# A change to a kernel

A Trainium2 kernel in raw Bass. Each change is traced through the code before it is run; then its result is given, and at the end why.

## The inputs

From the reference program:

~~~python
D_MODEL = 1024
BATCH = 1
SEQ = 512
DEPTH = 1
N_Q_HEADS = 8
N_KV_HEADS = 2
HEAD_DIM = 64
ATTN_WIDTH = N_Q_HEADS * HEAD_DIM
WINDOW = 128
BLOCK = 128
CONV_WIDTH = D_MODEL - ATTN_WIDTH
CONV_K = 3
QKV_COLS = (N_Q_HEADS + 2 * N_KV_HEADS) * HEAD_DIM
IN_COLS = QKV_COLS + 3 * CONV_WIDTH
N_EXPERTS = 32
TOP_K = 4
D_FF = D_MODEL
SWIGLU_ALPHA = 1.702
SWIGLU_LIMIT = 7.0
MOE_BLOCK = 128
EPS = 1e-5
kernel_name = "hymba_conv_swa_sink_alibi_moe"
_drawn_inputs = setup_inputs
def setup_inputs(seed: int = 0) -> dict:
    key = jax.random.key(seed)
    ks = jax.random.split(key, 16)
    f32 = jnp.float32
    nrm = lambda k, shape, scale: jax.random.normal(k, shape, f32) * scale
    return {
        'x': nrm(ks[0], (BATCH, SEQ, D_MODEL), 1.0),
        'g_mix': 1.0 + nrm(ks[1], (DEPTH, D_MODEL), 0.02),
        'w_in': nrm(ks[2], (DEPTH, D_MODEL, IN_COLS), D_MODEL ** -0.5),
        'conv_w': nrm(ks[3], (DEPTH, CONV_K, CONV_WIDTH), CONV_K ** -0.5),
        'sinks': nrm(ks[4], (DEPTH, N_Q_HEADS), 0.5),
        'g_attn_out': 1.0 + nrm(ks[5], (DEPTH, ATTN_WIDTH), 0.02),
        'g_conv_out': 1.0 + nrm(ks[6], (DEPTH, CONV_WIDTH), 0.02),
        'w_out': nrm(ks[7], (DEPTH, D_MODEL, D_MODEL), D_MODEL ** -0.5),
        'g_ffn': 1.0 + nrm(ks[8], (DEPTH, D_MODEL), 0.02),
        'w_router': nrm(ks[9], (DEPTH, D_MODEL, N_EXPERTS), D_MODEL ** -0.5),
        'b_router': nrm(ks[10], (DEPTH, N_EXPERTS), 0.01),
        'w1': nrm(ks[11], (DEPTH, N_EXPERTS, D_MODEL, 2 * D_FF), D_MODEL ** -0.5),
        'b1': nrm(ks[12], (DEPTH, N_EXPERTS, 2 * D_FF), 0.02),
        'w2': nrm(ks[13], (DEPTH, N_EXPERTS, D_FF, D_MODEL), D_FF ** -0.5),
        'b2': nrm(ks[14], (DEPTH, N_EXPERTS, D_MODEL), 0.02),
        'g_final': 1.0 + nrm(ks[15], (D_MODEL,), 0.02),
    }
def setup_inputs(seed=0):
    import zlib
    import numpy as np
    out = dict(_drawn_inputs(seed))
    spreads = {}
    factors = {'b1': 6.77, 'b2': 7.859, 'g_final': 2.865}
    for name, (base, spread) in spreads.items():
        noise = np.random.default_rng([zlib.crc32(name.encode()), seed]).standard_normal(out[name].shape)
        drawn = base * np.exp(spread * noise) if base else spread * noise
        out[name] = __import__('jax').numpy.asarray(drawn.astype(out[name].dtype))
    for name, factor in factors.items():
        out[name] = (out[name] * factor).astype(out[name].dtype)
    return out
~~~

## The kernel

This version passes the check below. Parts that the changes do not touch are left out, as marked.

~~~python
from contextlib import ExitStack
import concourse.bass as bass
from concourse import mybir
F32 = mybir.dt.float32
BF16 = mybir.dt.bfloat16
I32 = mybir.dt.int32
U32 = mybir.dt.uint32
ALU = mybir.AluOpType
ACT = mybir.ActivationFunctionType
AX_X = mybir.AxisListType.X
P = 128
D = 1024
SEQ = 512
TB = SEQ // P
KT = D // P
HEADS, KV_HEADS, HD = 8, 2, 64
GRP = HEADS // KV_HEADS
AW = HEADS * HD
CW = D - AW
CT = CW // P
CONV_K = 3
QKV = (HEADS + 2 * KV_HEADS) * HD
CONV_COLS = 3 * CW
E = 32
TOPK = 4
FF = 1024
STEPS = 4
FC = FF // STEPS
FK = FC // P
ALPHA = 1.702
LIMIT = 7.0
EPS = 1e-5
NEG = -1e30
UNUSED = 1 << 20
ROWS = SEQ * TOPK
LIST_BLOCKS = SEQ // P
MAX_OVERFLOW = ROWS // (P + 1)
OVF_ROWS = 16
def head_place(h):
    return (h % 2) * (HEADS // 2) + h // 2
def place_head(at):
    return (at % (HEADS // 2)) * 2 + at // (HEADS // 2)
def layer_kernel(nc, x, g_mix, w_in, conv_w, sinks, g_attn_out, g_conv_out, w_out,
                 g_ffn, w_router, b_router, w1, b1, w2, b2, g_final, out):
    ctx = ExitStack()
    with ctx:
        def sb(name, shape, dt=F32):
            return ctx.enter_context(nc.sbuf_tensor(name, shape, dt))
        def sem(name):
            return ctx.enter_context(nc.semaphore(name))
        h2_dram = nc.dram_tensor("h2_rows", (SEQ, D), F32).ap()
        list_dram = nc.dram_tensor("slot_list", (SEQ * E, 2), I32).ap()
        y_dram = nc.dram_tensor("expert_rows", (ROWS, D), F32).ap()
        ovf_dram = nc.dram_tensor("overflow_table", (OVF_ROWS, 4), I32).ap()
        X = sb("X", [P, TB, D])
        gain_a = sb("gain_a", [P, D])
        gain_ffn = sb("gain_ffn", [P, D])
        gain_attn = sb("gain_attn", [P, AW])
        ring1 = sb("ring1", [P, STEPS * KT * 2 * FC])
        ring2 = sb("ring2", [P, STEPS * FK * D])
        xnT = sb("xnT", [P, KT, SEQ])
        normed = sb("normed", [P, 2, D])
        scores = sb("scores", [P, HEADS, 2 * P])
        probsT = sb("probsT", [P, HEADS, 2, P])
        qT = sb("qT", [P, HEADS // 2, SEQ])
        kT = sb("kT", [P, KV_HEADS, SEQ])
        v_sb = sb("v_sb", [P, TB, P])
        c_gate = sb("c_gate", [P, SEQ])
        u_pad = sb("u_pad", [P, SEQ + CONV_K - 1])
        conv_y = sb("conv_y", [P, SEQ])
        convT = sb("convT", [P, CT, SEQ])
        attn_o = sb("attn_o", [P, AW])
        conv_junk = c_gate
        bias_split = sb("bias_split", [3 * E, 2 * FF + D], BF16)
        expert_sel = sb("expert_sel", [3 * E, E], BF16)
        bias_sel = sb("bias_sel", [3 * E, 2, P], BF16)
# ... lines 77 to 110 left out
        cur_slot = sb("cur_slot", [P, 2, 2], I32)
# ... lines 112 to 118 left out
        ps = ctx.enter_context(nc.psum_tensor("ps", [P, 8, 512], F32))
# ... lines 120 to 125 left out
        ring1_v = ring1[:, :].rearrange("p (s k h c) -> p s k h c", s=STEPS, k=KT, h=2)
        ring2_v = ring2[:, :].rearrange("p (s k n) -> p s k n", s=STEPS, k=FK)
        list_fill = slots[:, :, :, :].rearrange("p b e w -> p (b e w)")
        conv_sq = normed[:, :, :].rearrange("p a (c t) -> p (a c) t", c=2)
        attnT = qT
        picked = attn_o[:, 0:TOPK * E].rearrange("p (k e) -> p k e", k=TOPK)
        gathered = scores[:, :, :].rearrange("p (b c) s -> p b (c s)", b=2)
        blockT = probsT[:, :, :, :].rearrange("p (b c) k s -> p b (c k) s", b=2)
        gated_y = normed
        step_v = xnT[:, :, :].rearrange("p k t -> p (k t)")
        glu_c = step_v[:, 0:2 * FC].rearrange("p (b c) -> p b c", b=2)
# ... lines 137 to 142 left out
        X_SUM, X_STD, X_R, O_SUM, O_STD, O_R, C_STD, H_SUM, H_STD, H_R, F_SUM, F_STD, F_R = range(0, 13 * TB, TB)
        B_H, B_Y, B_T, B_X = 0, 2, 4, 5
# ... lines 145 to 149 left out
        w1_in = [sem(f"w1_in{j}") for j in range(STEPS)]
# ... lines 151 to 159 left out
        convproj_done, c_ready, conv_read = sem("convproj_done"), sem("c_ready"), sem("conv_read")
        convy_ready, sq_ready, convT_ready = sem("convy_ready"), sem("sq_ready"), sem("convT_ready")
        probs_turned, pT_act, pT_dve = sem("probs_turned"), sem("pT_act"), sem("pT_dve")
        pv_done, o_ready, ostd_ready, on_ready = sem("pv_done"), sem("o_ready"), sem("ostd_ready"), sem("on_ready")
# ... lines 164 to 172 left out
        list_filled, list_written, slots_in, tok_ready = sem("list_filled"), sem("list_written"), sem("slots_in"), sem("tok_ready")
        cur_copied, cur_ready = sem("cur_copied"), sem("cur_ready")
        rows_in = [sem(f"rows_in{b}") for b in range(2)]
        rows_cleared = sem("rows_cleared")
        rows_turned, blockT_a, blockT_b = sem("rows_turned"), sem("blockT_a"), sem("blockT_b")
        w1_done, h_read, glu_ready, lin_ready, sig_ready = sem("w1_done"), sem("h_read"), sem("glu_ready"), sem("lin_ready"), sem("sig_ready")
        prod_ready, actv_ready, act_turned, actT_ready = sem("prod_ready"), sem("actv_ready"), sem("act_turned"), sem("actT_ready")
        w2_done, y_ready = sem("w2_done"), sem("y_ready")
        y_out = [sem(f"y_out{b}") for b in range(2)]
        rows_ovf, y_ovf = sem("rows_ovf"), sem("y_ovf")
        all_scattered = sem("all_scattered")
        yrow_in = [sem(f"yrow_in{t}") for t in range(TB)]
        sum_ready, fstd_ready, fin_ready, out_written = sem("sum_ready"), sem("fstd_ready"), sem("fin_ready"), sem("out_written")
        dve_final, act_final = sem("dve_final"), sem("act_final")
        block = ctx.enter_context(nc.Block())
        def expert_blocks(eng, run):
            run(0, 0)
            run(1, 1)
            with eng.Fori(2, E - 2, 2) as i:
                run(i, 0)
                run(i + 1, 1)
            run(E - 2, 0)
            run(E - 1, 1)
        def overflow_blocks(eng, run):
            eng.wait_ge(ovf_in, 16)
            n_ovf = eng.value_load(ovf_row[0:1, 2:3], min_val=0, max_val=MAX_OVERFLOW)
            with eng.Fori(0, MAX_OVERFLOW) as o:
                with eng.If(n_ovf > o):
                    run(o, o + E)
        @block.sync
        def _(sp):
# ... lines 204 to 236 left out
            def load_w1(j, e):
                src = w1[0, e].rearrange("(k p) (h c) -> p k h c", p=P, h=2)
                for h in range(2):
                    sp.dma_start(ring1_v[:, j, :, h, :], src[:, :, h, j * FC:(j + 1) * FC]).then_inc(w1_in[j], 16)
            def load_w2(j, e):
                src = w2[0, e].rearrange("(s k p) n -> p s k n", p=P, k=FK)
                sp.dma_start(ring2_v[:, j, :, :], src[:, j, :, :]).then_inc(w2_in[j], 16)
            def load(i, _parity):
                for j in range(STEPS):
                    if isinstance(i, int) and i == 0:
                        if j == 0:
                            sp.wait_ge(convproj_done, CT)
                        if j == STEPS - 1:
                            sp.wait_ge(scores_read, TB)
                            sp.wait_ge(biases_ready, 2)
                        load_w1(j, i)
                        continue
                    sp.wait_ge(w1_done, (i - 1) * STEPS + j + 1)
                    load_w1(j, i)
                    sp.wait_ge(w2_done, (i - 1) * STEPS + j + 1)
                    load_w2(j, i)
                if isinstance(i, int) and i == 0:
# ... lines 259 to 262 left out
            def load_overflow(o, i):
                e = sp.value_load(ovf_row[0:1, bass.ds(o * 4, 1)], min_val=0, max_val=E - 1)
                for j in range(STEPS):
                    sp.wait_ge(w1_done, (i - 1) * STEPS + j + 1)
                    load_w1(j, e)
                    sp.wait_ge(w2_done, (i - 1) * STEPS + j + 1)
                    load_w2(j, e)
            overflow_blocks(sp, load_overflow)
# ... lines 271 to 279 left out
        def _(pe):
            mm = pe.matmul
            def turn_rows(src, bank):
                for k in range(KT):
                    ins = pe.transpose(ps[:, bank + k // 4, (k % 4) * P:(k % 4 + 1) * P],
                                       src[:, k * P:(k + 1) * P], ident[:, :])
                return ins
# ... lines 287 to 310 left out
            def turn_o(n):
                pe.wait_ge(on_ready, n + 1)
                if n >= 1:
                    pe.wait_ge(attnT_ready, n)
                for c in range(AW // P):
                    ins = pe.transpose(ps[:, 7, c * P:(c + 1) * P], attn_o[:, c * P:(c + 1) * P], ident[:, :])
                ins.then_inc(o_turned, 1)
# ... lines 318 to 408 left out
            def rank(t):
                g = 4 * (t % 2)
                pe.wait_ge(chosen_ready, t + 1)
                if t == 0:
                    pe.wait_ge(consts_ready, 2)
                ins = mm(ps[:, g + 3, 0:E], earlier[:, :], chosen[:, t, :], start=True, stop=(t == 0))
                if t:
                    ins = mm(ps[:, g + 3, 0:E], ones_bf[:, :], chosen_cum[:, t, :], start=False, stop=True)
                ins.then_inc(rank_done, 1)
# ... lines 418 to 424 left out
            pe.wait_ge(entries_ready, TB - 1)
            mm(ps[0:E, 0, 0:1], chosen_cum[:, TB, :], ones_bf[:, 0:1], start=True, stop=True).then_inc(counts_done, 1)
            pe.wait_ge(nb_ready, 1)
            mm(ps[0:OVF_ROWS, 1, 0:E], ovf_nb16[:, :], upto[:, :], start=True, stop=True)
            mm(ps[0:OVF_ROWS, 1, E:2 * E], ovf_nb16[:, :], ident_bf[:, :], start=True, stop=True).then_inc(prefix_done, 1)
            def turn_block(i, parity):
                pe.wait_ge(rows_in[parity], 16 * (i // 2 + 1) if isinstance(i, int) else half_up(i, parity) * 16)
                if not (isinstance(i, int) and i == 0):
                    pe.wait_ge(blockT_a, i)
                    pe.wait_ge(blockT_b, i)
                turn_rows(gathered[:, parity, :], B_X).then_inc(rows_turned, 1)
            def half_up(i, parity):
                return (i + 2 - parity) // 2
            def w1_step(i, j, parity):
                s = i * STEPS + j
                if j == 0:
                    pe.wait_ge(blockT_a, i + 1)
                    pe.wait_ge(blockT_b, i + 1)
                    pe.wait_ge(cur_ready, i + 1)
                if not isinstance(s, int) or s >= 2:
                    pe.wait_ge(h_read, s - 1)
                pe.wait_ge(w1_in[j], (i + 1) * 32)
                h = ps[:, B_H + j % 2, :]
                mm(h, bias_sel[:, parity, :], bias_split[:, 0:2 * FF].rearrange("p (h c) -> p h c", h=2)[:, :, j * FC:(j + 1) * FC],
                   start=True, stop=False)
                for k in range(KT):
                    ins = mm(h, blockT[:, parity, k, :], ring1_v[:, j, k, :, :].rearrange("p h c -> p (h c)"),
                             start=False, stop=(k == KT - 1))
                ins.then_inc(w1_done, 1)
            def turn_act(i, j):
                s = i * STEPS + j
                pe.wait_ge(actv_ready, s + 1)
                if not isinstance(s, int) or s >= 1:
                    pe.wait_ge(actT_ready, s)
                for k in range(FK):
                    ins = pe.transpose(ps[:, B_T, k * P:(k + 1) * P], act_v[:, j % 2, k * P:(k + 1) * P], ident[:, :])
                ins.then_inc(act_turned, 1)
# ... lines 462 to 495 left out
            def drain(i, parity):
                turn_act(i, 3)
                w2_step(i, 2, parity)
                w2_step(i, 3, parity)
# ... lines 500 to 503 left out
            drain(E - 1, 1)
            def overflow(o, i):
                pe.wait_ge(rows_ovf, (o + 1) * 16)
                pe.wait_ge(blockT_a, i)
                pe.wait_ge(blockT_b, i)
                turn_rows(gathered[:, 0, :], B_X).then_inc(rows_turned, 1)
                for j in range(STEPS):
                    w1_step(i, j, 0)
                    if j >= 1:
                        turn_act(i, j - 1)
                    if j >= 2:
                        w2_step(i, j - 2, 0)
                drain(i, 0)
            overflow_blocks(pe, overflow)
        @block.vector
        def _(dve):
            v = nc.vector
            chain = [0]
            def then(ins):
                chain[0] += 1
                ins.then_inc(dve_step, 1)
                dve.wait_ge(dve_step, chain[0])
            def norm(src, dst, gain, std_col, r_col, done):
                then(v.reciprocal(stat[:, r_col:r_col + 1], stat[:, std_col:std_col + 1]))
                return v.scalar_tensor_tensor(out=dst, in0=src, scalar=stat[:, r_col:r_col + 1], in1=gain,
                                              op0=ALU.mult, op1=ALU.mult).then_inc(done, 1)
            def xnT_half(t, bank, done):
                return v.tensor_copy(xnT[:, 4:8, t * P:(t + 1) * P],
                                     ps[:, bank, :].rearrange("p (k t) -> p k t", k=4)).then_inc(done, 1)
# ... lines 533 to 556 left out
            for n in range(TB):
# ... lines 558 to 570 left out
                then(v.tensor_tensor(smax[:, 5, :], smax[:, 4, :], esink[:, :], ALU.add))
                then(v.reciprocal(smax[:, 5, :], smax[:, 5, :]))
                dve.wait_ge(c_ready, n + 1)
                then(v.tensor_tensor(u_pad[:, CONV_K - 1:], c_gate[:, :], ps[:, 2, :], ALU.mult))
                if n >= 1:
                    dve.wait_ge(sq_ready, n)
                then(v.tensor_scalar(conv_y[:, :], u_pad[:, 0:SEQ], conv_wc[:, 0, n:n + 1], None, ALU.mult))
# ... lines 578 to 582 left out
                dve.sem_inc(convy_ready, 1)
                v.tensor_scalar(convT[:, n, :], conv_y[:, :], g_conv[:, n:n + 1], None, ALU.mult).then_inc(convT_ready, 1)
                for c in (1, 3):
                    dve.wait_ge(probs_turned, GRP * n + c + 1)
# ... lines 587 to 627 left out
            def place(t):
                b = t % 2
                dve.wait_ge(rank_done, t + 1)
                then(v.scalar_tensor_tensor(out=rankrow[:, b, :], in0=ps[:, 4 * b + 3, 0:E], scalar=float(E), in1=iota_e[:, 0, :],
                                            op0=ALU.mult, op1=ALU.add))
                then(v.tensor_tensor(picked[:, :, :], onehot[:, b, :, :], rankrow[:, b, :].unsqueeze(1).to_broadcast([P, TOPK, E]), ALU.mult))
                then(v.tensor_reduce(row_f[:, b, :], picked[:, :, :], AX_X, ALU.add))
                v.tensor_copy(row_i[:, t, :], row_f[:, b, :]).then_inc(entries_ready, 1)
# ... lines 636 to 666 left out
            v.tensor_copy(ovf_tab[:, :], ovf_f[:, 0:4]).then_inc(ovf_ready, 1)
            dve.wait_ge(slots_in, 16)
            v.tensor_scalar(slot_tok[:, :].unsqueeze(2), slots[:, :, :, :].rearrange("p b e w -> p (b e) w")[:, :, 0:1],
                            2, None, ALU.logical_shift_right).then_inc(tok_ready, 1)
            def block_rows(i):
                dve.wait_ge(rows_turned, i + 1)
                yield_parity = parity_of[0]
                v.tensor_copy(blockT[:, yield_parity, 4:8, :],
                              ps[:, B_X + 1, :].rearrange("p (k t) -> p k t", k=4)).then_inc(blockT_b, 1)
            parity_of = [0]
            def swiglu(i, j):
                s = i * STEPS + j
                b = j % 2
                h = ps[:, B_H + b, :]
                dve.wait_ge(w1_done, s + 1)
                v.tensor_scalar(glu_c[:, b, :], h[:, 0:FC], LIMIT, None, ALU.min).then_inc(glu_ready, 1)
                v.tensor_scalar(lin_c[:, b, :], h[:, FC:2 * FC], LIMIT, -LIMIT, ALU.min, ALU.max).then_inc(h_read, 1)
                dve.wait_ge(glu_ready, s + 1)
                dve.wait_ge(h_read, s + 1)
                v.scalar_tensor_tensor(out=prod[:, b, :], in0=lin_c[:, b, :], scalar=1.0, in1=glu_c[:, b, :],
                                       op0=ALU.add, op1=ALU.mult).then_inc(prod_ready, 1)
                dve.wait_ge(prod_ready, s + 1)
                dve.wait_ge(sig_ready, s + 1)
                if not isinstance(s, int) or s >= 2:
                    dve.wait_ge(act_turned, s - 1)
                v.tensor_tensor(act_v[:, b, :], prod[:, b, :], sig[:, b, :], ALU.mult).then_inc(actv_ready, 1)
            def elementwise(i, parity):
                swiglu(i, 0)
                swiglu(i, 1)
                swiglu(i, 2)
                if not (isinstance(i, int) and i == E - 1):
                    parity_of[0] = 1 - parity
                    if not (isinstance(i, int) and i == 0):
                        dve.wait_ge(w1_done, i * STEPS)
                    block_rows(i + 1)
                swiglu(i, 3)
            dve.wait_ge(ovf_in, 16)
            parity_of[0] = 0
            block_rows(0)
            expert_blocks(dve, elementwise)
            def overflow(o, i):
                parity_of[0] = 0
                block_rows(i)
                for j in range(STEPS):
                    swiglu(i, j)
            overflow_blocks(dve, overflow)
            dve.wait_ge(gfinal_in, 16)
            for t in range(TB):
# ... lines 715 to 725 left out
                v.scalar_tensor_tensor(out=y[:, 0, :], in0=X[:, t, :], scalar=stat[:, F_R + t:F_R + t + 1], in1=gain_a[:, :],
                                       op0=ALU.mult, op1=ALU.mult).then_inc(fin_ready, 1)
        @block.scalar
        def _(act):
            a = nc.scalar
            chain = [0]
            def then(ins):
                chain[0] += 1
                ins.then_inc(act_step, 1)
                act.wait_ge(act_step, chain[0])
            def row_std(src, junk, n, total, col, done):
                then(a.activation(junk, src, ACT.Square, accum_out=stat[:, total:total + 1]))
                a.activation(stat[:, col:col + 1], stat[:, total:total + 1], ACT.Sqrt, scale=1.0 / n, bias=eps_col[:, :]).then_inc(done, 1)
            def xnT_half(t, bank, done):
                a.activation(xnT[:, 0:4, t * P:(t + 1) * P], ps[:, bank, :].rearrange("p (k t) -> p k t", k=4),
                             ACT.Copy).then_inc(done, 1)
# ... lines 742 to 751 left out
            act.wait_ge(proj_done, 2)
            a.activation(qT[:, 0, :], ps[:, 5, :], ACT.Copy).then_inc(proj_act, 1)
            act.wait_ge(proj_done, 4)
            a.activation(qT[:, 2, :], ps[:, 7, :], ACT.Copy).then_inc(proj_act, 1)
            act.wait_ge(proj_done, 6)
            a.activation(v_sb[:, :, :], ps[:, 5, :].rearrange("p (t d) -> p t d", t=TB), ACT.Copy).then_inc(proj_act, 1)
            for n in range(TB):
                k0 = 0 if n else 1
# ... lines 760 to 764 left out
                act.wait_ge(convproj_done, n + 1)
                if n >= 1:
                    act.wait_ge(conv_read, n)
                a.activation(c_gate[:, :], ps[:, 1, :], ACT.Copy).then_inc(c_ready, 1)
                for c in (0, 2):
                    act.wait_ge(probs_turned, GRP * n + c + 1)
                    if c == 0 and n >= 1:
                        act.wait_ge(pv_done, n)
                    a.activation(probsT[:, 2 * c:2 * c + 2, k0:2, :],
                                 ps[:, 4, :].rearrange("p (h k t) -> p h k t", h=2, k=2)[:, :, k0:2, :], ACT.Copy).then_inc(pT_act, 1)
                act.wait_ge(convy_ready, n + 1)
                a.activation(conv_sq[:, n, :], conv_y[:, :], ACT.Square).then_inc(sq_ready, 1)
                act.wait_ge(o_ready, n + 1)
                row_std(attn_o[:, :], conv_junk[:, :], AW, O_SUM + n, O_STD + n, ostd_ready)
                act.wait_ge(o_turned, n + 1)
                a.activation(attnT[:, :, n * P:(n + 1) * P], ps[:, 7, :].rearrange("p (c t) -> p c t", c=AW // P),
                             ACT.Copy).then_inc(attnT_ready, 1)
            act.wait_ge(csum_done, 1)
            a.activation(stat[:, C_STD:C_STD + TB], ps[:, 6, 0:TB], ACT.Sqrt, scale=1.0 / CW, bias=eps_col[:, :]).then_inc(cstd_ready, 1)
# ... lines 784 to 794 left out
                    b = u % 2
                    a.activation(top_x[:, b, :], top8[:, b, 0:TOPK], ACT.Exp, bias=rt_small[:, b, 0:1],
                                 accum_out=rt_small[:, b, 1:2]).then_inc(gexp_ready, 1)
            def first_half_rows(i, parity):
                act.wait_ge(rows_turned, i + 1)
                a.activation(blockT[:, parity, 0:4, :], ps[:, B_X, :].rearrange("p (k t) -> p k t", k=4),
                             ACT.Copy).then_inc(blockT_a, 1)
            def turned_act(i, j):
                s = i * STEPS + j
                act.wait_ge(act_turned, s + 1)
                if not isinstance(s, int) or s >= 2:
                    act.wait_ge(w2_done, s - 1)
                a.activation(actT[:, j % 2, :, :], ps[:, B_T, 0:FC].rearrange("p (k t) -> p k t", k=FK),
                             ACT.Copy).then_inc(actT_ready, 1)
            def sigmoid(i, j):
                s = i * STEPS + j
                act.wait_ge(glu_ready, s + 1)
                if not isinstance(s, int) or s >= 2:
                    act.wait_ge(actv_ready, s - 1)
                a.activation(sig[:, j % 2, :], glu_c[:, j % 2, :], ACT.Sigmoid, scale=ALPHA).then_inc(sig_ready, 1)
            def result(i, parity):
                act.wait_ge(w2_done, (i + 1) * STEPS)
                act.wait_ge(cur_ready, i + 1)
                if isinstance(i, int):
                    if i >= 2:
                        act.wait_ge(y_out[parity], 16 * (i // 2))
                else:
                    act.wait_ge(y_out[parity], (i - parity) // 2 * 16)
                a.activation(gated_y[:, parity, :], ps_y, ACT.Copy,
                             scale=cur_slot[:, parity, 1:2].bitcast(F32)).then_inc(y_ready, 1)
            def evacuate(i, parity):
                first = isinstance(i, int) and i == 0
                if not first:
                    turned_act(i - 1, 3)
                sigmoid(i, 0)
                turned_act(i, 0)
                sigmoid(i, 1)
                if not first:
                    result(i - 1, 1 - parity)
                turned_act(i, 1)
                sigmoid(i, 2)
                if not (isinstance(i, int) and i == E - 1):
                    if not first:
                        act.wait_ge(w1_done, i * STEPS)
                    first_half_rows(i + 1, 1 - parity)
                turned_act(i, 2)
                sigmoid(i, 3)
            act.wait_ge(h2_stored, 16 * TB)
            first_half_rows(0, 0)
            expert_blocks(act, evacuate)
            turned_act(E - 1, 3)
            result(E - 1, 1)
            def overflow(o, i):
                first_half_rows(i, 0)
                for j in range(STEPS):
                    if j:
                        turned_act(i, j - 1)
                    sigmoid(i, j)
                turned_act(i, STEPS - 1)
                act.wait_ge(w2_done, (i + 1) * STEPS)
                act.wait_ge(cur_ready, i + 1)
                act.wait_ge(y_out[0], 16 * E // 2)
                a.activation(gated_y[:, 0, :], ps_y, ACT.Copy, scale=cur_slot[:, 0, 1:2].bitcast(F32)).then_inc(y_ready, 1)
            overflow_blocks(act, overflow)
            for t in range(TB):
# ... lines 860 to 864 left out
        def _(pool):
            g = nc.gpsimd
            chain = [0]
            def then(ins):
                chain[0] += 1
                ins.then_inc(pool_step, 1)
                pool.wait_ge(pool_step, chain[0])
            def keep_unless_zero(view, base, pattern, mult, fill):
                return g.affine_select(out=view, in_=view, compare_op=ALU.not_equal, fill=fill, base=base,
                                       pattern=pattern, channel_multiplier=mult)
# ... lines 875 to 906 left out
            def split(cols, n):
                raw = bias_raw[:, 0:n]
                for s in range(3):
                    for q in range(s, 3):
                        then(g.tensor_copy(bias_split[q * E:(q + 1) * E, cols:cols + n], raw[q * E:(q + 1) * E, :]))
                    if s < 2:
                        for q in range(s + 1, 3):
                            then(g.tensor_tensor(raw[q * E:(q + 1) * E, :], raw[q * E:(q + 1) * E, :],
                                                 bias_split[q * E:(q + 1) * E, cols:cols + n], ALU.subtract))
# ... lines 916 to 928 left out
            g.dma_start(slots[:, :, :, :].rearrange("p b e w -> p b (e w)"),
                        list_dram.rearrange("(b p e) w -> p b (e w)", p=P, e=E)).then_inc(slots_in, 16)
            pool.wait_ge(ovf_ready, 2)
            g.dma_start(ovf_dram, ovf_tab[:, :]).then_inc(ovf_stored, 16)
# ... lines 933 to 936 left out
            g.memset(gathered[:, :, :], 0.0).then_inc(rows_cleared, 1)
            pool.wait_ge(slots_in, 16)
            pool.wait_ge(tok_ready, 1)
            pool.wait_ge(rows_cleared, 1)
            last_token, last_row = pool.to_reg(SEQ - 1), pool.to_reg(ROWS - 1)
            slots_flat = slots[:, :, :, :].rearrange("p b e w -> p (b e) w")
            def fetch(i, parity, expert, column, done):
                g.tensor_copy(cur_tok[:, parity, :], slot_tok[:, bass.ds(column, 1)])
                g.tensor_copy(cur_slot[:, parity, :].unsqueeze(1), slots_flat[:, bass.ds(column, 1), :])
                g.tensor_copy(bias_sel[:, parity, :], expert_sel[:, bass.ds(expert, 1)].to_broadcast([3 * E, P])).then_inc(cur_copied, 1)
                pool.wait_ge(cur_copied, i + 1)
                pool.sem_inc(cur_ready, 1)
                g.indirect_dma_start(gathered[:, parity, :], None, h2_dram, bass.IndirectOffsetOnAxis(cur_tok[:, parity, :], 0),
                                     bounds_check=last_token, oob_is_err=False).then_inc(done, 16)
            def prepare(i, parity):
                if not isinstance(i, int) or i >= 2:
                    pool.wait_ge(rows_turned, i - 1)
                    pool.wait_ge(w2_done, (i - 2) * STEPS + 1)
                    pool.wait_ge(y_out[parity], 16 * (i // 2) if isinstance(i, int) else (i - parity) // 2 * 16)
                fetch(i, parity, i, i, rows_in[parity])
            def scatter(i, parity, done):
                pool.wait_ge(slots_in, 16)
                pool.wait_ge(y_ready, i + 1)
                g.indirect_dma_start(y_dram, bass.IndirectOffsetOnAxis(cur_slot[:, parity, 0:1], 0), gated_y[:, parity, :], None,
                                     bounds_check=last_row, oob_is_err=False).then_inc(done, 16)
            def move(i, parity):
                if isinstance(i, int) and i == 0:
                    prepare(0, 0)
                else:
                    scatter(i - 1, 1 - parity, y_out[1 - parity])
                if not (isinstance(i, int) and i == E - 1):
                    prepare(i + 1, 1 - parity)
            pool.wait_ge(h2_stored, 16 * TB)
            expert_blocks(pool, move)
            scatter(E - 1, 1, y_out[1])
            for b in range(2):
                pool.wait_ge(y_out[b], 16 * E // 2)
            def overflow(o, i):
                e = pool.value_load(ovf_row[0:1, bass.ds(o * 4, 1)], min_val=0, max_val=E - 1)
                column = pool.value_load(ovf_row[0:1, bass.ds(o * 4 + 1, 1)], min_val=0, max_val=LIST_BLOCKS * E - 1)
                fetch(i, 0, e, column, rows_ovf)
                scatter(i, 0, y_ovf)
                pool.wait_ge(y_ovf, (o + 1) * 16)
            overflow_blocks(pool, overflow)
            pool.sem_inc(all_scattered, 1)
_INS = ["x", "g_mix", "w_in", "conv_w", "sinks", "g_attn_out", "g_conv_out", "w_out",
        "g_ffn", "w_router", "b_router", "w1", "b1", "w2", "b2", "g_final"]
def kernel(**inputs):
# ... lines 985 to 990 left out
    for name in _INS:
        a = _np.ascontiguousarray(inputs[name])
        arrays[f"in_{name}"] = a
        args.append(nc.dram_tensor(f"in_{name}", a.shape, _mybir.dt.from_np(a.dtype), kind="ExternalInput").ap())
    args.append(nc.dram_tensor("out", (1, SEQ, D), F32, kind="ExternalOutput").ap())
# ... lines 996 to 999 left out
~~~

## The check

Each version is built for the chip and then run in the instruction-level simulator with its race detector on. The run must end, and the outputs must be finite and agree with the reference within bounds. A version can fail by a data race, a semaphore race, a deadlock, NaN or inf, wrong values, a read of memory that it has not written, or a refusal by the build. The simulator fills memory that was never written with NaN and refuses most reads of bytes that still belong to an earlier tile.

## Change 1, to the kernel above

~~~diff
--- before.py
+++ after.py
@@ -2,6 +2,7 @@
 import concourse.bass as bass
 from concourse import mybir
 F32 = mybir.dt.float32
+F32R = mybir.dt.float32r
 BF16 = mybir.dt.bfloat16
 I32 = mybir.dt.int32
 U32 = mybir.dt.uint32
@@ -27,6 +28,9 @@
 STEPS = 4
 FC = FF // STEPS
 FK = FC // P
+PIECES = 4
+PK = KT // PIECES
+PIECE = PK * 2 * FC
 ALPHA = 1.702
 LIMIT = 7.0
 EPS = 1e-5
@@ -46,6 +50,8 @@
     with ctx:
         def sb(name, shape, dt=F32):
             return ctx.enter_context(nc.sbuf_tensor(name, shape, dt))
+        def sb_r(name, shape, offset):
+            return nc.alloc_sbuf_tensor_at(name, shape, F32R, offset=offset)
         def sem(name):
             return ctx.enter_context(nc.semaphore(name))
         h2_dram = nc.dram_tensor("h2_rows", (SEQ, D), F32).ap()
@@ -57,20 +63,19 @@
         gain_ffn = sb("gain_ffn", [P, D])
         gain_attn = sb("gain_attn", [P, AW])
         ring1 = sb("ring1", [P, STEPS * KT * 2 * FC])
+        w1_lo = sb_r("w1_lo", [P, STEPS, PIECES, PIECE], nc.sbuf_base - STEPS * KT * 2 * FC * 4)
         ring2 = sb("ring2", [P, STEPS * FK * D])
         xnT = sb("xnT", [P, KT, SEQ])
         normed = sb("normed", [P, 2, D])
         scores = sb("scores", [P, HEADS, 2 * P])
         probsT = sb("probsT", [P, HEADS, 2, P])
-        qT = sb("qT", [P, HEADS // 2, SEQ])
-        kT = sb("kT", [P, KV_HEADS, SEQ])
-        v_sb = sb("v_sb", [P, TB, P])
-        c_gate = sb("c_gate", [P, SEQ])
+        blockT_hi = sb_r("blockT_hi", [P, 2, KT, P], nc.sbuf_base - HEADS * 2 * P * 4)
+        mixer = sb("mixer", [P, PIECES * PIECE + 2 * KT * P])
+        w1_hi = sb_r("w1_hi", [P, PIECES, PIECE], nc.sbuf_base - (PIECES * PIECE + 2 * KT * P) * 4)
+        blockT_lo = sb_r("blockT_lo", [P, 2, KT, P], nc.sbuf_base - 2 * KT * P * 4)
         u_pad = sb("u_pad", [P, SEQ + CONV_K - 1])
         conv_y = sb("conv_y", [P, SEQ])
-        convT = sb("convT", [P, CT, SEQ])
         attn_o = sb("attn_o", [P, AW])
-        conv_junk = c_gate
         bias_split = sb("bias_split", [3 * E, 2 * FF + D], BF16)
         expert_sel = sb("expert_sel", [3 * E, E], BF16)
         bias_sel = sb("bias_sel", [3 * E, 2, P], BF16)
@@ -127,10 +132,14 @@
         ring2_v = ring2[:, :].rearrange("p (s k n) -> p s k n", s=STEPS, k=FK)
         list_fill = slots[:, :, :, :].rearrange("p b e w -> p (b e w)")
         conv_sq = normed[:, :, :].rearrange("p a (c t) -> p (a c) t", c=2)
+        qT = mixer[:, 0:4 * SEQ].rearrange("p (a t) -> p a t", a=HEADS // 2)
+        kT = mixer[:, 4 * SEQ:6 * SEQ].rearrange("p (g t) -> p g t", g=KV_HEADS)
+        v_sb = mixer[:, 6 * SEQ:7 * SEQ].rearrange("p (t d) -> p t d", t=TB)
+        c_gate = mixer[:, 7 * SEQ:8 * SEQ]
+        convT = mixer[:, 8 * SEQ:12 * SEQ].rearrange("p (c t) -> p c t", c=CT)
         attnT = qT
         picked = attn_o[:, 0:TOPK * E].rearrange("p (k e) -> p k e", k=TOPK)
         gathered = scores[:, :, :].rearrange("p (b c) s -> p b (c s)", b=2)
-        blockT = probsT[:, :, :, :].rearrange("p (b c) k s -> p b (c k) s", b=2)
         gated_y = normed
         step_v = xnT[:, :, :].rearrange("p k t -> p (k t)")
         glu_c = step_v[:, 0:2 * FC].rearrange("p (b c) -> p b c", b=2)
@@ -174,16 +183,20 @@
         cur_copied, cur_ready = sem("cur_copied"), sem("cur_ready")
         rows_in = [sem(f"rows_in{b}") for b in range(2)]
         rows_cleared = sem("rows_cleared")
-        rows_turned, blockT_a, blockT_b = sem("rows_turned"), sem("blockT_a"), sem("blockT_b")
-        w1_done, h_read, glu_ready, lin_ready, sig_ready = sem("w1_done"), sem("h_read"), sem("glu_ready"), sem("lin_ready"), sem("sig_ready")
+        rows_turned, rows_hi, rows_lo = sem("rows_turned"), sem("rows_hi"), sem("rows_lo")
+        hi_ready, lo_ready, w1_used, slot_ready = sem("hi_ready"), sem("lo_ready"), sem("w1_used"), sem("slot_ready")
+        h_read, glu_ready, sig_ready = sem("h_read"), sem("glu_ready"), sem("sig_ready")
         prod_ready, actv_ready, act_turned, actT_ready = sem("prod_ready"), sem("actv_ready"), sem("act_turned"), sem("actT_ready")
         w2_done, y_ready = sem("w2_done"), sem("y_ready")
+        scatter_begun = sem("scatter_begun")
         y_out = [sem(f"y_out{b}") for b in range(2)]
         rows_ovf, y_ovf = sem("rows_ovf"), sem("y_ovf")
         all_scattered = sem("all_scattered")
         yrow_in = [sem(f"yrow_in{t}") for t in range(TB)]
         sum_ready, fstd_ready, fin_ready, out_written = sem("sum_ready"), sem("fstd_ready"), sem("fin_ready"), sem("out_written")
         dve_final, act_final = sem("dve_final"), sem("act_final")
+        def raw_piece(j, q):
+            return ring1_v[:, j, q * PK:(q + 1) * PK, :, :].rearrange("p k h c -> p (k h c)")
         block = ctx.enter_context(nc.Block())
         def expert_blocks(eng, run):
             run(0, 0)
@@ -251,7 +264,7 @@
                             sp.wait_ge(biases_ready, 2)
                         load_w1(j, i)
                         continue
-                    sp.wait_ge(w1_done, (i - 1) * STEPS + j + 1)
+                    sp.wait_ge(w1_used, ((i - 1) * STEPS + j + 1) * PIECES)
                     load_w1(j, i)
                     sp.wait_ge(w2_done, (i - 1) * STEPS + j + 1)
                     load_w2(j, i)
@@ -263,7 +276,7 @@
             def load_overflow(o, i):
                 e = sp.value_load(ovf_row[0:1, bass.ds(o * 4, 1)], min_val=0, max_val=E - 1)
                 for j in range(STEPS):
-                    sp.wait_ge(w1_done, (i - 1) * STEPS + j + 1)
+                    sp.wait_ge(w1_used, ((i - 1) * STEPS + j + 1) * PIECES)
                     load_w1(j, e)
                     sp.wait_ge(w2_done, (i - 1) * STEPS + j + 1)
                     load_w2(j, e)
@@ -430,27 +443,29 @@
             def turn_block(i, parity):
                 pe.wait_ge(rows_in[parity], 16 * (i // 2 + 1) if isinstance(i, int) else half_up(i, parity) * 16)
                 if not (isinstance(i, int) and i == 0):
-                    pe.wait_ge(blockT_a, i)
-                    pe.wait_ge(blockT_b, i)
+                    pe.wait_ge(rows_lo, i * 2)
                 turn_rows(gathered[:, parity, :], B_X).then_inc(rows_turned, 1)
             def half_up(i, parity):
                 return (i + 2 - parity) // 2
             def w1_step(i, j, parity):
                 s = i * STEPS + j
                 if j == 0:
-                    pe.wait_ge(blockT_a, i + 1)
-                    pe.wait_ge(blockT_b, i + 1)
+                    pe.wait_ge(rows_lo, (i + 1) * 2)
                     pe.wait_ge(cur_ready, i + 1)
                 if not isinstance(s, int) or s >= 2:
                     pe.wait_ge(h_read, s - 1)
-                pe.wait_ge(w1_in[j], (i + 1) * 32)
                 h = ps[:, B_H + j % 2, :]
                 mm(h, bias_sel[:, parity, :], bias_split[:, 0:2 * FF].rearrange("p (h c) -> p h c", h=2)[:, :, j * FC:(j + 1) * FC],
                    start=True, stop=False)
-                for k in range(KT):
-                    ins = mm(h, blockT[:, parity, k, :], ring1_v[:, j, k, :, :].rearrange("p h c -> p (h c)"),
-                             start=False, stop=(k == KT - 1))
-                ins.then_inc(w1_done, 1)
+                for q in range(PIECES):
+                    pe.wait_ge(lo_ready, s * PIECES + q + 1)
+                    for k in range(q * PK, (q + 1) * PK):
+                        cols = slice((k % PK) * 2 * FC, (k % PK + 1) * 2 * FC)
+                        x_hi, x_lo = blockT_hi[:, parity, k, :], blockT_lo[:, parity, k, :]
+                        mm(h, x_hi, w1_hi[:, q, cols], start=False, stop=False)
+                        mm(h, x_hi, w1_lo[:, j, q, cols], start=False, stop=False)
+                        ins = mm(h, x_lo, w1_hi[:, q, cols], start=False, stop=(k == KT - 1))
+                    ins.then_inc(w1_used, 1)
             def turn_act(i, j):
                 s = i * STEPS + j
                 pe.wait_ge(actv_ready, s + 1)
@@ -504,8 +519,7 @@
             drain(E - 1, 1)
             def overflow(o, i):
                 pe.wait_ge(rows_ovf, (o + 1) * 16)
-                pe.wait_ge(blockT_a, i)
-                pe.wait_ge(blockT_b, i)
+                pe.wait_ge(rows_lo, i * 2)
                 turn_rows(gathered[:, 0, :], B_X).then_inc(rows_turned, 1)
                 for j in range(STEPS):
                     w1_step(i, j, 0)
@@ -571,7 +585,7 @@
                 then(v.tensor_tensor(smax[:, 5, :], smax[:, 4, :], esink[:, :], ALU.add))
                 then(v.reciprocal(smax[:, 5, :], smax[:, 5, :]))
                 dve.wait_ge(c_ready, n + 1)
-                then(v.tensor_tensor(u_pad[:, CONV_K - 1:], c_gate[:, :], ps[:, 2, :], ALU.mult))
+                then(v.tensor_tensor(u_pad[:, CONV_K - 1:], c_gate, ps[:, 2, :], ALU.mult))
                 if n >= 1:
                     dve.wait_ge(sq_ready, n)
                 then(v.tensor_scalar(conv_y[:, :], u_pad[:, 0:SEQ], conv_wc[:, 0, n:n + 1], None, ALU.mult))
@@ -668,19 +682,27 @@
             dve.wait_ge(slots_in, 16)
             v.tensor_scalar(slot_tok[:, :].unsqueeze(2), slots[:, :, :, :].rearrange("p b e w -> p (b e) w")[:, :, 0:1],
                             2, None, ALU.logical_shift_right).then_inc(tok_ready, 1)
-            def block_rows(i):
-                dve.wait_ge(rows_turned, i + 1)
-                yield_parity = parity_of[0]
-                v.tensor_copy(blockT[:, yield_parity, 4:8, :],
-                              ps[:, B_X + 1, :].rearrange("p (k t) -> p k t", k=4)).then_inc(blockT_b, 1)
-            parity_of = [0]
-            def swiglu(i, j):
+            def low_rows(i, parity):
+                for b in range(2):
+                    dve.wait_ge(rows_hi, i * 2 + b + 1)
+                    half = slice(4 * b, 4 * b + 4)
+                    v.tensor_tensor(blockT_lo[:, parity, half, :], ps[:, B_X + b, :].rearrange("p (k t) -> p k t", k=4),
+                                    blockT_hi[:, parity, half, :].bitcast(F32), ALU.subtract).then_inc(rows_lo, 1)
+            def low_piece(i, j, q):
+                dve.wait_ge(hi_ready, (i * STEPS + j) * PIECES + q + 1)
+                v.tensor_tensor(w1_lo[:, j, q, :], raw_piece(j, q), w1_hi[:, q, :].bitcast(F32), ALU.subtract).then_inc(lo_ready, 1)
+            def swiglu(i, j, after):
+                if after:
+                    for q in range(PIECES - 1):
+                        low_piece(*after, q)
                 s = i * STEPS + j
                 b = j % 2
                 h = ps[:, B_H + b, :]
-                dve.wait_ge(w1_done, s + 1)
+                dve.wait_ge(w1_used, (s + 1) * PIECES)
                 v.tensor_scalar(glu_c[:, b, :], h[:, 0:FC], LIMIT, None, ALU.min).then_inc(glu_ready, 1)
                 v.tensor_scalar(lin_c[:, b, :], h[:, FC:2 * FC], LIMIT, -LIMIT, ALU.min, ALU.max).then_inc(h_read, 1)
+                if after:
+                    low_piece(*after, PIECES - 1)
                 dve.wait_ge(glu_ready, s + 1)
                 dve.wait_ge(h_read, s + 1)
                 v.scalar_tensor_tensor(out=prod[:, b, :], in0=lin_c[:, b, :], scalar=1.0, in1=glu_c[:, b, :],
@@ -691,24 +713,24 @@
                     dve.wait_ge(act_turned, s - 1)
                 v.tensor_tensor(act_v[:, b, :], prod[:, b, :], sig[:, b, :], ALU.mult).then_inc(actv_ready, 1)
             def elementwise(i, parity):
-                swiglu(i, 0)
-                swiglu(i, 1)
-                swiglu(i, 2)
-                if not (isinstance(i, int) and i == E - 1):
-                    parity_of[0] = 1 - parity
-                    if not (isinstance(i, int) and i == 0):
-                        dve.wait_ge(w1_done, i * STEPS)
-                    block_rows(i + 1)
-                swiglu(i, 3)
+                last = isinstance(i, int) and i == E - 1
+                for j in range(STEPS):
+                    swiglu(i, j, (i, j + 1) if j < STEPS - 1 else None if last else (i + 1, 0))
+                    if j == 2 and not last:
+                        if not (isinstance(i, int) and i == 0):
+                            dve.wait_ge(w1_used, i * STEPS * PIECES)
+                        low_rows(i + 1, 1 - parity)
             dve.wait_ge(ovf_in, 16)
-            parity_of[0] = 0
-            block_rows(0)
+            for q in range(PIECES):
+                low_piece(0, 0, q)
+            low_rows(0, 0)
             expert_blocks(dve, elementwise)
             def overflow(o, i):
-                parity_of[0] = 0
-                block_rows(i)
+                low_rows(i, 0)
+                for q in range(PIECES):
+                    low_piece(i, 0, q)
                 for j in range(STEPS):
-                    swiglu(i, j)
+                    swiglu(i, j, (i, j + 1) if j < STEPS - 1 else None)
             overflow_blocks(dve, overflow)
             dve.wait_ge(gfinal_in, 16)
             for t in range(TB):
@@ -765,7 +787,7 @@
                 act.wait_ge(convproj_done, n + 1)
                 if n >= 1:
                     act.wait_ge(conv_read, n)
-                a.activation(c_gate[:, :], ps[:, 1, :], ACT.Copy).then_inc(c_ready, 1)
+                a.activation(c_gate, ps[:, 1, :], ACT.Copy).then_inc(c_ready, 1)
                 for c in (0, 2):
                     act.wait_ge(probs_turned, GRP * n + c + 1)
                     if c == 0 and n >= 1:
@@ -775,7 +797,7 @@
                 act.wait_ge(convy_ready, n + 1)
                 a.activation(conv_sq[:, n, :], conv_y[:, :], ACT.Square).then_inc(sq_ready, 1)
                 act.wait_ge(o_ready, n + 1)
-                row_std(attn_o[:, :], conv_junk[:, :], AW, O_SUM + n, O_STD + n, ostd_ready)
+                row_std(attn_o[:, :], c_gate, AW, O_SUM + n, O_STD + n, ostd_ready)
                 act.wait_ge(o_turned, n + 1)
                 a.activation(attnT[:, :, n * P:(n + 1) * P], ps[:, 7, :].rearrange("p (c t) -> p c t", c=AW // P),
                              ACT.Copy).then_inc(attnT_ready, 1)
@@ -795,10 +817,17 @@
                     b = u % 2
                     a.activation(top_x[:, b, :], top8[:, b, 0:TOPK], ACT.Exp, bias=rt_small[:, b, 0:1],
                                  accum_out=rt_small[:, b, 1:2]).then_inc(gexp_ready, 1)
-            def first_half_rows(i, parity):
+            def high_rows(i, parity):
                 act.wait_ge(rows_turned, i + 1)
-                a.activation(blockT[:, parity, 0:4, :], ps[:, B_X, :].rearrange("p (k t) -> p k t", k=4),
-                             ACT.Copy).then_inc(blockT_a, 1)
+                for b in range(2):
+                    a.activation(blockT_hi[:, parity, 4 * b:4 * b + 4, :], ps[:, B_X + b, :].rearrange("p (k t) -> p k t", k=4),
+                                 ACT.Copy).then_inc(rows_hi, 1)
+            def high_piece(i, j, q):
+                n = (i * STEPS + j) * PIECES + q
+                act.wait_ge(w1_in[j], (i + 1) * 32)
+                if not isinstance(n, int) or n >= PIECES:
+                    act.wait_ge(w1_used, n - PIECES + 1)
+                a.activation(w1_hi[:, q, :], raw_piece(j, q), ACT.Copy).then_inc(hi_ready, 1)
             def turned_act(i, j):
                 s = i * STEPS + j
                 act.wait_ge(act_turned, s + 1)
@@ -814,7 +843,7 @@
                 a.activation(sig[:, j % 2, :], glu_c[:, j % 2, :], ACT.Sigmoid, scale=ALPHA).then_inc(sig_ready, 1)
             def result(i, parity):
                 act.wait_ge(w2_done, (i + 1) * STEPS)
-                act.wait_ge(cur_ready, i + 1)
+                act.wait_ge(slot_ready, i + 1)
                 if isinstance(i, int):
                     if i >= 2:
                         act.wait_ge(y_out[parity], 16 * (i // 2))
@@ -822,37 +851,43 @@
                     act.wait_ge(y_out[parity], (i - parity) // 2 * 16)
                 a.activation(gated_y[:, parity, :], ps_y, ACT.Copy,
                              scale=cur_slot[:, parity, 1:2].bitcast(F32)).then_inc(y_ready, 1)
+            def step(i, j, before, after):
+                if after:
+                    for q in range(PIECES - 1):
+                        high_piece(*after, q)
+                if before:
+                    turned_act(*before)
+                sigmoid(i, j)
+                if after:
+                    high_piece(*after, PIECES - 1)
             def evacuate(i, parity):
                 first = isinstance(i, int) and i == 0
-                if not first:
-                    turned_act(i - 1, 3)
-                sigmoid(i, 0)
-                turned_act(i, 0)
-                sigmoid(i, 1)
-                if not first:
-                    result(i - 1, 1 - parity)
-                turned_act(i, 1)
-                sigmoid(i, 2)
-                if not (isinstance(i, int) and i == E - 1):
-                    if not first:
-                        act.wait_ge(w1_done, i * STEPS)
-                    first_half_rows(i + 1, 1 - parity)
-                turned_act(i, 2)
-                sigmoid(i, 3)
+                last = isinstance(i, int) and i == E - 1
+                for j in range(STEPS):
+                    step(i, j, (i, j - 1) if j else None if first else (i - 1, STEPS - 1),
+                         (i, j + 1) if j < STEPS - 1 else None if last else (i + 1, 0))
+                    if j == 1 and not first:
+                        result(i - 1, 1 - parity)
+                    if j == 2 and not last:
+                        if not first:
+                            act.wait_ge(w1_used, i * STEPS * PIECES)
+                        high_rows(i + 1, 1 - parity)
+            for q in range(PIECES):
+                high_piece(0, 0, q)
             act.wait_ge(h2_stored, 16 * TB)
-            first_half_rows(0, 0)
+            high_rows(0, 0)
             expert_blocks(act, evacuate)
             turned_act(E - 1, 3)
             result(E - 1, 1)
             def overflow(o, i):
-                first_half_rows(i, 0)
+                high_rows(i, 0)
+                for q in range(PIECES):
+                    high_piece(i, 0, q)
                 for j in range(STEPS):
-                    if j:
-                        turned_act(i, j - 1)
-                    sigmoid(i, j)
+                    step(i, j, (i, j - 1) if j else None, (i, j + 1) if j < STEPS - 1 else None)
                 turned_act(i, STEPS - 1)
                 act.wait_ge(w2_done, (i + 1) * STEPS)
-                act.wait_ge(cur_ready, i + 1)
+                act.wait_ge(slot_ready, i + 1)
                 act.wait_ge(y_out[0], 16 * E // 2)
                 a.activation(gated_y[:, 0, :], ps_y, ACT.Copy, scale=cur_slot[:, 0, 1:2].bitcast(F32)).then_inc(y_ready, 1)
             overflow_blocks(act, overflow)
@@ -942,7 +977,6 @@
             slots_flat = slots[:, :, :, :].rearrange("p b e w -> p (b e) w")
             def fetch(i, parity, expert, column, done):
                 g.tensor_copy(cur_tok[:, parity, :], slot_tok[:, bass.ds(column, 1)])
-                g.tensor_copy(cur_slot[:, parity, :].unsqueeze(1), slots_flat[:, bass.ds(column, 1), :])
                 g.tensor_copy(bias_sel[:, parity, :], expert_sel[:, bass.ds(expert, 1)].to_broadcast([3 * E, P])).then_inc(cur_copied, 1)
                 pool.wait_ge(cur_copied, i + 1)
                 pool.sem_inc(cur_ready, 1)
@@ -951,21 +985,28 @@
             def prepare(i, parity):
                 if not isinstance(i, int) or i >= 2:
                     pool.wait_ge(rows_turned, i - 1)
-                    pool.wait_ge(w2_done, (i - 2) * STEPS + 1)
-                    pool.wait_ge(y_out[parity], 16 * (i // 2) if isinstance(i, int) else (i - parity) // 2 * 16)
+                    pool.wait_ge(w1_used, (i - 1) * STEPS * PIECES)
                 fetch(i, parity, i, i, rows_in[parity])
+            def take_slots(parity, column):
+                g.tensor_copy(cur_slot[:, parity, :].unsqueeze(1), slots_flat[:, bass.ds(column, 1), :]).then_inc(slot_ready, 1)
             def scatter(i, parity, done):
-                pool.wait_ge(slots_in, 16)
+                pool.wait_ge(slot_ready, i + 1)
                 pool.wait_ge(y_ready, i + 1)
+                pool.sem_inc(scatter_begun, 1)
                 g.indirect_dma_start(y_dram, bass.IndirectOffsetOnAxis(cur_slot[:, parity, 0:1], 0), gated_y[:, parity, :], None,
                                      bounds_check=last_row, oob_is_err=False).then_inc(done, 16)
             def move(i, parity):
                 if isinstance(i, int) and i == 0:
                     prepare(0, 0)
-                else:
-                    scatter(i - 1, 1 - parity, y_out[1 - parity])
                 if not (isinstance(i, int) and i == E - 1):
                     prepare(i + 1, 1 - parity)
+                if not isinstance(i, int):
+                    pool.wait_ge(y_out[parity], (i - parity) // 2 * 16)
+                elif i >= 2:
+                    pool.wait_ge(y_out[parity], 16 * (i // 2))
+                take_slots(parity, i)
+                if not (isinstance(i, int) and i == 0):
+                    scatter(i - 1, 1 - parity, y_out[1 - parity])
             pool.wait_ge(h2_stored, 16 * TB)
             expert_blocks(pool, move)
             scatter(E - 1, 1, y_out[1])
@@ -975,6 +1016,7 @@
                 e = pool.value_load(ovf_row[0:1, bass.ds(o * 4, 1)], min_val=0, max_val=E - 1)
                 column = pool.value_load(ovf_row[0:1, bass.ds(o * 4 + 1, 1)], min_val=0, max_val=LIST_BLOCKS * E - 1)
                 fetch(i, 0, e, column, rows_ovf)
+                take_slots(0, column)
                 scatter(i, 0, y_ovf)
                 pool.wait_ge(y_ovf, (o + 1) * 16)
             overflow_blocks(pool, overflow)
~~~

### Trace

1. The diff, hunk by hunk.
 - Constants: `F32R`; PIECES=4, PK=2, PIECE=2·2·256=1024.
 - `sb_r` places F32R tensors at given offsets: `w1_lo` on ring1, `blockT_hi` on probsT, `w1_hi` and `blockT_lo` on `mixer`. qT, kT, v_sb, c_gate and convT become mixer views.
 - Semaphores: out go blockT_a, blockT_b, w1_done, lin_ready; in come rows_hi, rows_lo, hi_ready, lo_ready, w1_used, slot_ready, scatter_begun.
 - SP waits on w1_used; PE runs three products per k; DVE gains low_rows and low_piece; ACT gains high_rows, high_piece and step.
 - Pool: the cur_slot copy moves to take_slots; move is reordered.

2. Addresses. The removed buffers are 8+4+2+2+8 = 24 KiB per partition; mixer is 4096+2048 = 6144 floats = 24 KiB. No growth. The views end at 12·512 = 6144. `w1_hi` takes floats 0–4095 (qT, kT, v_sb, c_gate) and `blockT_lo` takes 4096–6143 (convT). `blockT_hi` is 2·8·128 = 2048 floats, the size of probsT. Each `sb_r` follows its host with no other `sb` between, so the subtraction gives the host's start (for `blockT_lo`, float 4096 of `mixer`) if `nc.sbuf_base` is the next free byte and a placed tensor does not move it; the builder's code is not printed.

3. Does `w1_lo[:, j, q, :]` match `raw_piece(j, q)`? The first starts at j·4096+q·1024; the second at j·8·512 + q·2·512, the same float. The subtraction is elementwise at identical addresses, so each element is read before its own overwrite, with no shifted overlap.

4. Are the mixer's old contents dead when `high_piece(0, 0, q)` writes `w1_hi`? It waits only for `w1_in[0]`, which SP may meet as early as `convproj_done` = CT. On ACT's own stream, however, it follows the `gexp_ready` loop over all tiles. That needs each tile's router scores, hence its h, hence out_proj's reads of attnT. Those bodies are partly left out, but the data flow forces the order. kT, v_sb and c_gate are read before out_proj. `blockT_lo` is written by DVE after routing, and convT's last reader, out_proj, precedes that. probsT dies with `pv_done`.

5. Pieces, first trip. (0,0,q): n = 0..3, no reuse wait; hi_ready 1..4. DVE waits hi_ready q+1, gives lo_ready q+1; PE waits `s * PIECES + q + 1` = q+1. Step (0,1): n=4+q, ACT waits w1_used q+1, which is the previous use of `w1_hi[:, q]`. Middle, block 10 step 2: s=42, n=168+q, ACT waits 165+q, the count after piece q of s=41. PE's use itself waited for DVE's subtraction, so DVE's read of `w1_hi` is covered too. Last, s=127: lo_ready reaches 512. Overflow i=32: n=512+q, wait 509+q, already met.

6. Ring reuse. SP waits `((i - 1) * STEPS + j + 1) * PIECES`: for i=1, j=0 that is 4, all pieces of s=0. The count implies lo_ready and hi_ready, so the raw read by ACT, the in-place write by DVE and PE's reads are all ordered before the DMA. The 32 on `w1_in[j]` needs both halves, and the next pair cannot start earlier.

7. Can the engines wait in a circle within a step? ACT: high pieces 0–2 of the next step, turned_act(j−1), sigmoid(j), high piece 3. DVE: low 0–2, then glu and lin, low piece 3, then prod and act. DVE's glu needs highs 0–2, which ACT issues before the sigmoid that needs glu. Low piece 3 needs high 3, after sigmoid(j), whose glu is already out. turned_act(j−1) needs PE's `turn_act`, which needs actv from DVE's previous swiglu. PE's w1 of step j needs nothing later than low 3 from swiglu(j−1). The chain always descends.

8. Does SP close a circle across blocks? High (i+1,0) sits in step(i,3); SP needs w1_used through (i,0) and w2_done(i−1,3), which `result(i-1)` already saw after step(i,1). High (i+1,1) needs w2 of (i,0), whose actT came in step(i,1). High (i+1,2) in step(i+1,1) needs w2 of (i,1), turned in step(i,2). High (i+1,3) needs w2 of (i,2), turned in step(i,3). Each supplier lies at least one step back. PE's main interleave is left out; the printed overflow order (w1 of j, turn_act of j−1, w2 of j−2) agrees with this.

9. Rows and PSUM. ACT reads bank 5 then 6; DVE reads bank 5 after rows_hi 2i+1 and bank 6 after 2i+2, so the two never share a bank. `turn_block` waits rows_lo 2i, which implies both readers of block i−1 have finished. For writes of parity 1−p, both engines wait w1_used = 16i, the end of block i−1. In overflow no such wait exists, but rows_turned follows PE's earlier matmuls, and the Trainium skill (TensorE) states matmuls complete in program order. Count: 32 blocks give rows_lo 64 = 32·2, what the first overflow asks. `low_rows` has one PSUM input and one SBUF input, as VectorE allows.

10. Pool. `prepare(i)` waits rows_turned i−1 and w1_used 16(i−1): block i−2's reads of `bias_sel` and its gather are over. `take_slots` for i=2 waits y_out[0] ≥ 16, the scatter of block 0; i=30: 240, scatters 0..28; i=31: 240, scatters 1..29. So neither ACT's scale read nor the scatter's index read of `cur_slot` is overrun. Is there a circle? move(i) waits for scatter i−2, issued in move(i−1). scatter(i−1) waits y_ready i, from `result(i-1)`, which waits slot_ready i, given in move(i−1). Closed. In overflow, take_slots follows the full y_out counts or y_ovf.

11. `scatter_begun` is only incremented; no printed wait uses it, which is harmless. Dropped names (w1_done, blockT) do not occur in any printed line after the change; unseen lines are not judged.

12. Numbers. hi is a copy into F32R, lo the remainder, both produced as F32R; hi·hi + hi·lo + lo·hi omits only lo·lo. If the copy does not round, lo is zero and the product is whatever F32R gives. The bias matmul keeps `start=True` alone in the bank, and the last product of k=7 stops. The Trainium skill does not say how F32R rounds or that the F32R operands are refused.

13. Weighing: no fault was met. The riskiest access is ACT's first `w1_hi` write over attnT, closed by ACT's position after the `gexp_ready` loop; next is the builder's acceptance of the placed F32R tensors. The forecast is that the version passes.

Verdict before the run: it passes the check (chance of passing: 80 in 100).

### Result

The version passed the check.

## Why change 1 passed

A near version failed with a data race:

~~~text
RaceCondition: Single-core race (core 0)
WRITE(bias_sel) without proper synchronization with prior op READ(bias_sel) which is PE instruction #620, but this WRITE is only synchronized with PE instructions through #611.
Prior Instruction I-1243 :  PE Matmult wait:S[h_read]>=2 out=[dt.float32@ps_set+512:[[4096, 128], [1, 512]]] in=[dt.bfloat16@bias_split_set+768:[[3072, 96], [1024, 2], [1, 256]], dt.bfloat16@bias_sel_set:[[256, 96], [1, 128]]] start_tensor_calc=True stop_tensor_calc=False tile_size=(128, 128) tile_position=(0, 0) 
[cut]
~~~

From that version to this one:

~~~diff
--- before.py
+++ after.py
@@ -189,4 +189,5 @@
         prod_ready, actv_ready, act_turned, actT_ready = sem("prod_ready"), sem("actv_ready"), sem("act_turned"), sem("actT_ready")
         w2_done, y_ready = sem("w2_done"), sem("y_ready")
+        scatter_begun = sem("scatter_begun")
         y_out = [sem(f"y_out{b}") for b in range(2)]
         rows_ovf, y_ovf = sem("rows_ovf"), sem("y_ovf")
@@ -985,5 +986,5 @@
                 if not isinstance(i, int) or i >= 2:
                     pool.wait_ge(rows_turned, i - 1)
-                    pool.wait_ge(w2_done, (i - 2) * STEPS + 1)
+                    pool.wait_ge(w1_used, (i - 1) * STEPS * PIECES)
                 fetch(i, parity, i, i, rows_in[parity])
             def take_slots(parity, column):
@@ -991,6 +992,6 @@
             def scatter(i, parity, done):
                 pool.wait_ge(slot_ready, i + 1)
-                pool.wait_ge(slots_in, 16)
                 pool.wait_ge(y_ready, i + 1)
+                pool.sem_inc(scatter_begun, 1)
                 g.indirect_dma_start(y_dram, bass.IndirectOffsetOnAxis(cur_slot[:, parity, 0:1], 0), gated_y[:, parity, :], None,
                                      bounds_check=last_row, oob_is_err=False).then_inc(done, 16)
~~~

The tightest place is the reuse of `bias_sel[:, parity, :]`. `move` now runs `prepare(i + 1, 1 - parity)` before `scatter(i - 1, ...)`. In the starting kernel, `scatter(i - 1)` came first; its `y_ready` wait rested on ACT's `w2_done` wait for the whole block. `prepare` also waited on `y_out[parity]`. Both protections left the path ahead of `fetch`.

The near version kept only `rows_turned, i - 1` and `w2_done, (i - 2) * STEPS + 1`. Its message names a PE read with `h_read>=2`. Since `w1_step` waits `s - 1`, s is 3: block 0, step 3, which fits bias offset 768 = 3·256 and bank 1. The overwriting copy is likely `fetch` of block 2, same parity. For i = 2 the old wait is `w2_done` ≥ 1, the first W2 step only, likely the point behind #611; #620 comes later.

This version waits `w1_used, (i - 1) * STEPS * PIECES` = 16 for i = 2. The sixteenth increment hangs on the last matmul of step 3, issued after that bias matmul, and the Trainium skill (TensorE) says matmuls complete in program order. The rule, from the code and message: a buffer's rewrite must be ordered after its last reader, here by a wait on a count reached after it. The dropped `slots_in` wait in `scatter` is already met earlier on Pool, and `scatter_begun` has no printed waiter.

The trace in hindsight. The forecast was right. Step 10 decided it: "w1_used 16(i−1)" gives 16 for block 2, 464 for block 30, each the end of block i−2, and so covers the read that the near version left open. The last step ranked a different access, the first `w1_hi` write, as riskiest.

Steps 4 and 8 rested partly on left-out lines (routing, out_proj, PE's main interleave), and step 2 on the unseen builder. The result settles, for the build and simulator, that the placed F32R tensors are accepted, that nothing deadlocks on the paths this run took and that the split product of step 12 stays within the check's bounds. A chip was not run.

To carry over. When a refill is moved ahead of the step whose waits used to cover it, check that the refill's own wait reaches a count incremented after the buffer's last reader, here the last W1 step rather than the first W2 step.
